# A change to a kernel

A Trainium2 kernel in Tile. Each change is traced through the code before it is run; then its result is given, and at the end why.

## The inputs

From the reference program:

~~~python
D_MODEL = 1024
BATCH = 1
SEQ = 512
DEPTH = 1
DEC_BATCH = 8
DEC_SEQ = 8
PAST_LEN = 1024
PAGE_SIZE = 128
N_HEADS_A = 4
HEAD_DIM_A = 128
WIDTH_A = N_HEADS_A * HEAD_DIM_A
N_HEADS_B = 8
HEAD_DIM_B = 64
WIDTH_B = N_HEADS_B * HEAD_DIM_B
MIX_WIDTH = WIDTH_A + WIDTH_B
CONV_WIDTH = 4
CONV_CH = 3 * WIDTH_A
DELTA_CHUNK = 64
DILATED_PATTERNS = ((128, 1), (512, 4), (2048, 16))
MAX_WINDOW = 2048
Q_BLOCK = 128
D_FF = 4 * D_MODEL
NORM_EPS = 1e-6
SPLIT_SIZES = (3 * WIDTH_A, WIDTH_A, N_HEADS_A, N_HEADS_A, WIDTH_B, WIDTH_B, WIDTH_B)
PROJ_COLS = sum(SPLIT_SIZES)
kernel_name = "hymba_gdn_dilated_swa_step"
_drawn_inputs = setup_inputs
def setup_inputs(seed: int = 0) -> dict:
    key = jax.random.key(seed)
    ks = jax.random.split(key, 20)
    wbuf = min(MAX_WINDOW, PAST_LEN)
    f32 = jnp.float32
    dt = jnp.exp(jax.random.uniform(ks[10], (DEPTH, N_HEADS_A), f32, np.log(1e-3), np.log(1e-1)))
    return {
        "x_prompt": jax.random.normal(ks[0], (BATCH, SEQ, D_MODEL), f32),
        "x_sample": jax.random.normal(ks[1], (DEC_BATCH, DEC_SEQ, D_MODEL), f32),
        "cache_swa_k": jax.random.normal(ks[2], (DEPTH, DEC_BATCH, wbuf, N_HEADS_B, HEAD_DIM_B), f32),
        "cache_swa_v": jax.random.normal(ks[3], (DEPTH, DEC_BATCH, wbuf, N_HEADS_B, HEAD_DIM_B), f32),
        "state_delta": 0.1 * jax.random.normal(ks[4], (DEPTH, DEC_BATCH, N_HEADS_A, HEAD_DIM_A, HEAD_DIM_A), f32),
        "state_conv": jax.random.normal(ks[5], (DEPTH, DEC_BATCH, CONV_WIDTH - 1, CONV_CH), f32),
        "norm1_g": 1.0 + 0.05 * jax.random.normal(ks[6], (DEPTH, D_MODEL), f32),
        "w_in": jax.random.normal(ks[7], (DEPTH, D_MODEL, PROJ_COLS), f32) * D_MODEL ** -0.5,
        "conv_w": jax.random.normal(ks[8], (DEPTH, CONV_WIDTH, CONV_CH), f32) * CONV_WIDTH ** -0.5,
        "a_log": jnp.log(jax.random.uniform(ks[9], (DEPTH, N_HEADS_A), f32, 1.0, 16.0)),
        "dt_bias": dt + jnp.log(-jnp.expm1(-dt)),
        "delta_norm_g": 1.0 + 0.05 * jax.random.normal(ks[11], (DEPTH, HEAD_DIM_A), f32),
        "q_norm_g": 1.0 + 0.05 * jax.random.normal(ks[12], (DEPTH, HEAD_DIM_B), f32),
        "k_norm_g": 1.0 + 0.05 * jax.random.normal(ks[13], (DEPTH, HEAD_DIM_B), f32),
        "w_o": jax.random.normal(ks[14], (DEPTH, MIX_WIDTH, D_MODEL), f32) * MIX_WIDTH ** -0.5,
        "norm2_g": 1.0 + 0.05 * jax.random.normal(ks[15], (DEPTH, D_MODEL), f32),
        "w_up": jax.random.normal(ks[16], (DEPTH, D_MODEL, D_FF), f32) * D_MODEL ** -0.5,
        "w_down": jax.random.normal(ks[17], (DEPTH, D_FF, D_MODEL), f32) * D_FF ** -0.5,
    }
def setup_inputs(seed=0):
    import zlib
    import numpy as np
    out = dict(_drawn_inputs(seed))
    spreads = {}
    factors = {'q_norm_g': 8.0, 'delta_norm_g': 2.756}
    for name, (base, spread) in spreads.items():
        noise = np.random.default_rng([zlib.crc32(name.encode()), seed]).standard_normal(out[name].shape)
        drawn = base * np.exp(spread * noise) if base else spread * noise
        out[name] = __import__('jax').numpy.asarray(drawn.astype(out[name].dtype))
    for name, factor in factors.items():
        out[name] = (out[name] * factor).astype(out[name].dtype)
    return out
~~~

## The kernel

This version passes the check below. Parts that the changes do not touch are left out, as marked.

~~~python
from collections import deque
from contextlib import ExitStack
import numpy as np
import concourse.bass as bass
import concourse.tile as tile
from concourse import mybir
from concourse._compat import with_exitstack
F32 = mybir.dt.float32
F32R = mybir.dt.float32r
AF = mybir.ActivationFunctionType
OP = mybir.AluOpType
AX = mybir.AxisListType
D, SEQ, NB, TS, PAST = 1024, 512, 8, 8, 1024
NT = SEQ + NB * TS
KT = D // 128
HA, DA, HB, DB = 4, 128, 8, 64
# ... lines 17 to 21 left out
TT = [(0, 128), (128, 128), (256, 128), (384, 128), (512, 64)]
PATTERNS = ((128, 1), (512, 4), (2048, 16))
KROWS = [r for r in range(512) if r % 16 < TS] + list(range(512, PAST))
NK = len(KROWS)
BS = 16
# ... lines 27 to 32 left out
def _consts():
# ... lines 34 to 37 left out
    par, h2, qi = (p // 16) % 2, (p // 8) % 2, p % 8
# ... lines 39 to 41 left out
    for bp in range(4):
# ... lines 43 to 60 left out
def _offsets():
    off, n = {}, {}
    for k, c in [(k, v.shape[1]) for k, v in _C.items()] + list(_PAR.items()):
        w = "cp" if k in _PAR else _GROUP.get(k, "c")
# ... lines 65 to 67 left out
_OFF, _NC = _offsets()
class Task:
    def __init__(self, gen, t, bias, fill):
        self.gen, self.t, self.bias, self.fill = gen, t, bias, fill
        self.e, self.cond, self.queue, self.fresh, self.marks = None, None, deque(), True, {}
class Flow:
    LAT = {("PE", "DVE"): 200, ("PE", "ACT"): 200, ("DVE", "ACT"): 200, ("DVE", "DVE"): 127,
           ("ACT", "ACT"): 0, ("PE", "PE"): 0, ("POOL", "POOL"): 100}
    TICK = 10240 / 3
    def __init__(self):
# ... lines 78 to 84 stand in the diff
        self.cur.fresh = False
    def do(self, fn):
        self.cur.queue.append((None, 0, fn, False, None))
    def at(self, t):
        c = self.cur
        self.do(lambda: setattr(c, "t", max(c.t, t)))
# ... lines 91 to 97 stand in the diff
        lat = 150 if e == "SP" else self.LAT.get((c.e, e), 140) if fresh or c.e != e else 0
        return max(self.free[e], c.t if c.fill or c.e is None else c.t + lat)
    def clock(self, s, cost, columns):
        w = int(s / self.TICK)
# ... lines 102 to 115 left out
        self.now = self.free[e] if c.fill else t
# ... lines 117 to 123 left out
    def advance(self, c):
        while True:
# ... lines 126 to 138 left out
            try:
                y = next(c.gen)
            except StopIteration:
                c.gen, y = None, None
            if callable(y):
                c.cond = y
            elif y:
                c.queue.append((None, 0, lambda y=y: setattr(c, "t", c.t + y), False, None))
    def run(self):
        while self.tasks:
            best, key = None, None
            n = -1
            while n != self.steps:
                n = self.steps
                for c in list(self.tasks):
                    if not (c.queue and c.queue[0][0]):
                        self.advance(c)
                self.tasks = [c for c in self.tasks if c.gen or c.queue]
# ... lines 157 to 164 stand in the diff
                return
            self.issue(best, at)
@with_exitstack
def hymba_step(ctx: ExitStack, tc: tile.TileContext, a):
    nc = tc.nc
    fl = Flow()
    done = set()
    PSUM = bass.MemoryType.PSUM
    cap, live, pools, home = {}, {}, {}, {}
    def klass(pool, name, n, uses):
        cap[name], pools[name], live[name] = n, pool, 0
        for u, m in uses.items():
            cap[u], live[u], home[u] = m, 0, name
    def get(use, shape, name, dt=F32):
        k = home[use]
        free = lambda: live[use] < cap[use] and live[k] < cap[k]
        while not free():
            yield free
        live[use] += 1
        live[k] += 1
        return pools[k].tile(shape, dt, name=name, tag=k, bufs=cap[k])
    def rel(*uses):
        def go():
            for u in uses:
                live[u] -= 1
                live[home[u]] -= 1
        fl.do(go)
    def sig(x):
        fl.do(lambda: done.add(x))
# ... lines 194 to 200 left out
    def mm(out, lhsT, rhs, start, stop, share=1):
        n = size(rhs) * (1 if rhs.dtype == F32R else 4)
        cost = max(n / 2.4 + 3, 108) if rhs.dtype == F32R else max(n / 2.4 + 4, 160 if n > 64 else 97)
        cost = cost if share == 1 else cost / share + 15
        fl.op("PE", (cost, n / share * lhsT.shape[0] / 128),
              lambda: nc.tensor.matmul(out, lhsT, rhs, start=start, stop=stop, skip_group_check=True))
    def tr(out, in_, k):
        fl.op("PE", (97, 230), lambda: nc.tensor.transpose(out, in_, ident[:k, :k]))
    def act(out, in_, func=AF.Copy, bias=0.0, scale=1.0, accum=None, mark=None, extra=0):
        cost = (51 if on_psum(in_) else 93) + size(in_) / 1.2 + extra
        cost += (93 if accum is not None else 0) + (93 if ap(bias) or ap(scale) else 0)
        fl.op("ACT", cost, lambda: nc.scalar.activation(out, in_, func, bias=bias, scale=scale,
                                                        accum_out=accum), mark)
# ... lines 214 to 216 left out
    def tt(out, x, y, op, mark=None):
        dve(lambda: nc.vector.tensor_tensor(out, x, y, op=op), out, x, mark=mark)
    def ts(out, x, s1, s2, op0, op1=None):
        k = {} if op1 is None else {"op1": op1}
        dve(lambda: nc.vector.tensor_scalar(out, x, s1, s2, op0=op0, **k), out, x, 61 if ap(s1) else 0, True)
# ... lines 222 to 224 left out
    def cp(out, x, mark=None):
        dve(lambda: nc.vector.tensor_copy(out, x), out, x, 0, True, mark)
# ... lines 227 to 240 left out
    def pool_set(out, v, mark=None):
        fl.op("POOL", 60 + size(out) / 0.96, lambda: nc.gpsimd.memset(out, v), mark)
    def pow_m_half(out, in_, n, mark=None):
        fl.op("POOL", 300 + 165 * n, lambda: nc.gpsimd.tensor_tensor(
            out, in_, neghalf[:in_.shape[0], :n], op=OP.pow), mark)
    def dma(dst, src, mark=None):
        fl.op("SP", 4 * size(dst) * dst.shape[0] / 360.0, lambda: nc.sync.dma_start(dst, src), mark)
    go_on = lambda t: None
    f = lambda t: t.bitcast(F32)
    cpool = ctx.enter_context(tc.tile_pool(name="consts", bufs=1))
    bpool = ctx.enter_context(tc.tile_pool(name="big", bufs=6))
    kpool = ctx.enter_context(tc.tile_pool(name="mid", bufs=13))
    upool = ctx.enter_context(tc.tile_pool(name="low", bufs=16))
    ppool = ctx.enter_context(tc.tile_pool(name="ps", bufs=8, space=PSUM))
    dram = ctx.enter_context(tc.tile_pool(name="dr", bufs=1, space=bass.MemoryType.DRAM))
# ... lines 256 to 263 stand in the diff
            next(get(use, shape, name, dt))
        except StopIteration as e:
            return e.value
# ... lines 267 to 273 stand in the diff
    items, chunk, ready = [], {}, {}
    for g, n, kk in GROUPS:
        for i in range(KT // kk):
            chunk[g, i] = len(items)
            items.append((a["w" + g][i], kk * n))
    for c in range(16):
        chunk["b", c] = len(items)
        items.append((a["wb"][c], 1024))
    for kh in (1, 0):
        for mp in range(4):
            chunk["o", mp, kh] = len(items)
            items.append((a["wo"][mp, kh], 1024))
# ... lines 286 to 289 left out
    for kind, c in order:
        for i in range(4):
            chunk[kind, c, i] = len(items)
            items.append((a["wu"][4 * c + i] if kind == "u" else a["wd"][c, i], 1024))
    raw = {}
    def load_w(i):
        src, cols = items[i]
        r = yield from get("wr", MID, "wr")
        dma(r[:, :cols], src, lambda t: raw.update({i: (r, t)}))
# ... lines 299 to 306 stand in the diff
        c = fl.cur
        fl.do(lambda: d.update({k: (v, c.t)}))
    def splitter():
        for i, (src, cols) in enumerate(items):
            yield lambda: i in raw
            r, t = raw.pop(i)
            h = yield from get("wh", MID, "wh", F32R)
            l = yield from get("wl", MID, "wl", F32R)
            fl.at(t)
            act(h[:, :cols], r[:, :cols])
            on_pool = chunk["b", 0] <= i < chunk["b", 15]
            (pool_tt if on_pool else tt)(l[:, :cols], r[:, :cols], f(h[:, :cols]), OP.subtract)
            mark(ready, i, (h, l))
            rel("wr")
    def take(i):
# ... lines 322 to 324 left out
        fl.at(t)
        return w
    xr = now("big", BIG, "xr")
    xh = now("big", BIG, "xh", F32R)
    xl = now("big", BIG, "xl", F32R)
    neghalf = ct([128, 8], "neghalf")
    var1 = ct([128, 5], "var1")
# ... lines 332 to 343 stand in the diff
        dma(ctile["cp"], a["cp"], go_on)
        for k in range(KT):
            dma(xr[:, k], a["xT"][:, k], lambda t, k=k: xt.update({k: t}))
# ... lines 347 to 358 stand in the diff
        acc = yield from get("st", [128, NT], "acc")
        sq = yield from get("st", [128, NT], "sq")
        xs2 = yield from get("k", [128, 1024], "xs2", F32R)
        xs2 = xs2.rearrange("p (k t) -> p k t", k=KT)
        for k in range(KT):
            yield lambda: k in xt
            fl.at(xt[k])
            g = C["g1"][:, k:k + 1]
# ... lines 367 to 369 left out
            for i, x in enumerate((xh, xl)):
                pool_cp(xs2[:, k, i * 64:(i + 1) * 64], f(x[:, k, 512:]), "xs")
            fl.do(lambda k=k, c=fl.cur: xk.update({("s", k): (0, c.marks["xs"])}))
        for k in range(KT):
            s = sq if k else acc
# ... lines 375 to 387 left out
    def token_sums(src):
        p = yield from get("x", [128, 5], "ssum")
        for t, (o, n) in enumerate(TT):
            mm(p[:n, t:t + 1], src[:, o:o + n], ones[:, 0:1], True, True)
        yield 0
        return p
    def moment(dst, p):
        for r0, r1, c0, c1 in ((0, 128, 0, 4), (0, 64, 4, 5)):
            ts(dst[r0:r1, c0:c1], p[r0:r1, c0:c1], 1.0 / D, EPS, OP.mult, OP.add)
    def row_bcast(dst, src):
        for t0, t1 in ((0, 4), (4, 5)):
            p = yield from get("x", [128, 512], "rowb")
            o0 = TT[t0][0]
            for t in range(t0, t1):
                o, n = TT[t]
                tr(p[:, o - o0:o - o0 + n], src[:n, t:t + 1].to_broadcast([n, 128]), n)
            w = min(512, NT - o0)
            act(dst[:, o0:o0 + w], p[:, :w])
            rel("x")
# ... lines 407 to 413 stand in the diff
        if g in ("q1", "k"):
            nat[g[0], t] = yield from get("nat", [128, 512], "nat")
        if g == "q2":
# ... lines 417 to 420 left out
        d = {"q1": lambda: nat["q", t][:, :260], "q2": lambda: nat["q", t][:, 260:],
             "k": lambda: nat["k", t], "v": lambda: vn[t]}[g]()
        parts = [(d, 0, n)] if g != "q2" else [(d, 0, 252), (ba[:, t], 252, 260)]
# ... lines 424 to 426 left out
        else:
            low = yield from get("sq", [64, 512], "low")
            act(low[:, :n], p[64:, :n])
            for d, c0, c1 in parts:
                tt(d[:64], p[:64, c0:c1], low[:, c0:c1], OP.add)
            if g == "v":
# ... lines 433 to 449 stand in the diff
            nch = KT // kk
            for i in range(nch):
                wh, wl = yield from take(chunk[g, i])
                for t, (o, m) in enumerate(TT):
                    if i == 0:
                        ps.append((yield from get("pa", [128, 512], "pa")))
                    for j in range(kk):
                        k = i * kk + j
                        if g == "q1":
                            w = ("s", k) if t == 4 else k
                            if w not in xk:
                                yield lambda: w in xk
                            fl.at(xk[w][1])
                        w_h, w_l = wh[:, j * n:(j + 1) * n], wl[:, j * n:(j + 1) * n]
                        if t < 4:
                            x_h, x_l = xh[:, k, o:o + m], xl[:, k, o:o + m]
                            mm(ps[t][:, :n], x_h, w_h, k == 0, False)
                            mm(ps[t][:, :n], x_h, w_l, False, False)
                            mm(ps[t][:, :n], x_l, w_h, False, k == KT - 1)
                        else:
                            mm(ps[t][:, :n], xs2[:, k], w_h, k == 0, False)
                            mm(ps[t][:, :n], xs2[:, k], w_l, False, k == KT - 1)
                        if j % 2:
                            yield 0
                    if i == nch - 1:
                        fl.spawn(take_a(g, t, n, ps[t]))
                rel("wh", "wl")
        rel("k")
        sig("proj_a")
    def qk_norm(w, t):
# ... lines 480 to 486 left out
        rel("sq")
        yield lambda: "rs1" in done
        ts(ss[:m, :8], ss[:m, :8], rq1[:m, t:t + 1], EPS, OP.mult, OP.add)
        pow_m_half(ss[:m, 8:], ss[:m, :8], 8)
        yield 0
        ts(ss[:m, 8:], ss[:m, 8:], rs1[:m, t:t + 1], None, OP.mult)
        x3 = x[:m].rearrange("p (h d) -> p h d", d=DB)
        tt(x3, x3, ss[:m, 8:, None].to_broadcast([m, 8, DB]), OP.mult)
        yield 0
        p = yield from get("pt", [128, 4, 128], "qkt")
        for i in range(4):
            tr(p[:, i, :m], x[:m, i * 128:(i + 1) * 128], m)
        rel("nat")
# ... lines 500 to 537 stand in the diff
        n = (i + 1) * 128
        rows = slice(0, 64), slice(64, 128)
        e = yield from get("ex", MID, "e")
        e = [e[:, h * 512:h * 512 + n] for h in range(2)]
        sm = small([128, 2, 4], "sm", 8)
        ps = []
        if u and ("s", u - 1) not in done:
            yield lambda: ("s", u - 1) in done
        for h in range(2):
            ps.append((yield from get("s", [128, 512], "sc")))
        sig(("s", u))
        for h in range(2):
            mm(ps[h][:, :n], qkT[rows[h], 0, p, i * 128:(i + 1) * 128], qkT[rows[h], 1, p, :n], True, True)
        yield 0
        for h in range(2):
            add_min(e[h], ps[h][:, :n], spb["t"][:, 512 - n:], sm[:, h, 0:1])
            rel("s")
            yield 0
        for h in range(2):
# ... lines 557 to 563 stand in the diff
            if u and ("x", u - 1) not in done:
                yield lambda: ("x", u - 1) in done
            pt = yield from get("pt", [128, 4, 128], "ptp")
# ... lines 567 to 575 stand in the diff
        yield 0
# ... lines 577 to 590 stand in the diff
            o = pvs.pop(p).rearrange("p a b -> p (a b)")
            act(mh, o)
            tt(ml, o, f(mh), OP.subtract)
            rel("pv")
            sig(("attn", p))
    kvq = []
    def kv_loader():
        for q in range(48):
            bp, r = divmod(q, 12)
            kind, r = divmod(r, 6)
            par, pc = divmod(r, 3)
            x = yield from get("kv", MID, "kv")
# ... lines 603 to 613 stand in the diff
            yield lambda: len(kvq) > used
            fl.at(kvq[used][1])
            return kvq[used][0].rearrange("p (a k) -> p a k", a=a_)
        for bp in range(4):
            s1 = yield from get("sp", [128, 512], "s1")
            s2 = yield from get("sp", [128, 320], "s2")
            for par in range(2):
                for pc in range(3):
                    x = yield from piece(4)
                    for p in range(4):
                        r = slice(p * 32, p * 32 + 32)
                        dst = s1[r, pc * 256:pc * 256 + 256] if pc < 2 else s2[r, :256]
                        mm(dst, qbd[:, p, 2 * bp + par], x[:, p], par == 0 and pc in (0, 2), False, 4)
                    used += 1
                    rel("kv")
                    yield 0
                for p in range(4):
# ... lines 631 to 637 stand in the diff
            tt(sm[:, 2:3], sm[:, 0:1], sm[:, 1:2], OP.min)
            yield 0
# ... lines 640 to 646 stand in the diff
                tr(p1[:, j], e[:, j * 128:(j + 1) * 128], 128)
            p2 = yield from get("sp", [128, 3, 128], "pts2")
            for j in range(2):
                tr(p2[:, j], e[:, 512 + j * 128:640 + j * 128], 128)
            tr(p2[:64, 2], e[:, NK:], 128)
            rel("es")
            yield 0
            act(x[:, :4], p1)
            cp(x[:, 4:6], p2[:, :2])
            cp(x[:64, 6], p2[:64, 2])
            rel("sp", "sp")
            o = yield from get("sp", [128, 2, 128], "os")
            for par in range(2):
# ... lines 660 to 678 left out
            pt = yield from get("sp", [128, 128], "ocT")
# ... lines 680 to 693 left out
    def gemm(wh, wl, x_h, x_l, nk, stride, off, after, need=None):
        for hf, (c0, c1) in enumerate(HALF):
            p = yield from get("g", [128, 288], "pg")
            for j in range(nk):
                s = slice(j * stride + off, j * stride + off + 128)
                if need and need(j, hf) not in done:
                    yield lambda: need(j, hf) in done
                mm(p, wh[:, s], x_h[:, j, c0:c1], j == 0, False)
                mm(p, wh[:, s], x_l[:, j, c0:c1], False, False)
                mm(p, wl[:, s], x_h[:, j, c0:c1], False, j == nk - 1)
                yield 0
            fl.spawn(after(hf, p))
    def proj_b():
        yield lambda: "proj_a" in done
        cap["wr"] = 2
        sil["qk"] = yield from get("big", [128, 8, NT], "silqk")
        sil["vz"] = yield from get("big", [128, 8, NT], "silvz")
        for c in range(16):
            wh, wl = yield from take(chunk["b", c])
# ... lines 713 to 722 stand in the diff
        sig("proj_b")
    def dest(kind, h):
        if kind < 2:
            return sil["qk"][:, 2 * h + kind]
# ... lines 727 to 730 left out
    def conv_in(c, hf, p, u):
        yield lambda: "rbc" in done
        if hf == 0:
            tt(u[:, 3:291], p, rbc[:, :288], OP.mult)
        else:
            tt(u[:, 291:515], p[:, :224], rbc[:, 288:512], OP.mult)
            tt(smp(u)[:, :, 3:], by8(p[:, 224:]), by8(rbc[:, 512:]), OP.mult)
            sig(("u", c))
        rel("g")
    def conv(c, u, y):
        h, kind = divmod(c, 3)
        ct_ = kind * HA + h
        us = smp(u)
        pool_set(u[:, 0:3], 0.0)
        act(us[:, :, 0:3], cvs[:, ct_].rearrange("p (b t) -> p b t", t=3))
        yield lambda: ("u", c) in done
        w = C["cw"][:, ct_ * 4:ct_ * 4 + 4]
        act(y[:, :600], u[:, 0:600], scale=w[:, 0:1])
        for i in range(1, 4):
            yield 0
            stt(y[:, :600], u[:, i:i + 600], w[:, i:i + 1], y[:, :600], OP.mult, OP.add)
        pool_cp(cvo[:, ct_, 0:3], u[:, 512:515], "cvo")
        pool_cp(cvo[:, ct_, 3:].rearrange("p (b t) -> p b t", t=3), us[:, :, 8:], "cvo")
        yield 0
        act(u[:, :600], y[:, :600], AF.Tanh, scale=0.5)
        yield 0
        d = dest(kind, h)
        stt(d[:, :512], u[:, :512], 1.0, y[:, :512], OP.add, OP.mult)
        stt(by8(d[:, 512:]), smp(u)[:, :, :8], 1.0, smp(y)[:, :, :8], OP.add, OP.mult)
        rel("cv", "cv")
        sig(("conv", kind, h))
# ... lines 762 to 768 left out
    def gate(h, y):
        yield lambda: ("z", h) in done
        d = dest(3, h)
        act(y[:, :NT], d, AF.Tanh, scale=0.5)
        yield 0
        stt(d, y[:, :NT], 1.0, d, OP.add, OP.mult)
        rel("cv")
        sig(("gate", h))
# ... lines 777 to 791 left out
        act(t0, t0, AF.Ln, bias=1.0, extra=2600)
# ... lines 793 to 843 left out
    kd, L, Vb, Tm, U, AT, S = ([None] * HA for _ in range(7))
    dx = {}
# ... lines 846 to 850 left out
    def head_decay(h):
        yield lambda: "decay" in done
        E = yield from get("E", [128, NT], "E")
# ... lines 854 to 856 left out
        ps = yield from get("x", [64, 64], "pgs")
# ... lines 858 to 869 left out
    def head_scores(h):
        yield lambda: all(("conv", i, h) in done for i in range(2)) and ("E", h) in done
        qT, kT = sil["qk"][:, 2 * h], sil["qk"][:, 2 * h + 1]
# ... lines 873 to 877 left out
        sb = yield from get("d", [64, 2, 64], "sb")
# ... lines 879 to 897 left out
        fl.join("rk")
        tt(brk[:, h], bet[:, :, h], rk[:, h], OP.mult)
        tt(s1[:, h], brk[:, h], rk[:, h], OP.mult)
        for c in range(4):
            stt(E4[:, c], kk[:, c], s1[:, h, c:c + 1], E4[:, c], OP.mult, OP.mult)
        stt(E1, sb[:, 0], s1[:64, h, 4:5], E1, OP.mult, OP.mult)
        yield 0
        dma(dap(dl, [[128, 128], [129 * 128, 4], [1, 128]], h * 4 * 129 * 128), E4, "dl")
        dma(dap(sl, [[64, 64], [1, 64]], h * 65 * 64), E1, go_on)
        rel("d", "d", "d", "E")
        fl.do(lambda c=fl.cur: dlt.append(c.marks["dl"]))
        sig(("L", h))
        yield 0
        pool_tt(at4, at4, C["mu"][:, None, :].to_broadcast([128, 4, 128]), OP.mult)
        pool_tt(AT[h][:64, 512:], AT[h][:64, 512:], C["mus"][:64], OP.mult)
        stt(s2n[:, h], s1[:, h], -1.0, eG[:, :, h], OP.mult, OP.mult)
        ts(sv[:, h], brk[:, h], 0.5, None, OP.mult)
# ... lines 915 to 921 stand in the diff
        yield lambda: "S" in spb
        dx["qv"] = yield from get("k", MID, "qv")
        for h in range(HA):
            kd[h] = chunks(big0[:, h * 640:(h + 1) * 640])
            L[h] = chunks(big0[:, 2560 + h * 512:3072 + h * 512])
            Vb[h] = dx["VB"][:, :, h]
            Tm[h] = chunks(big1[:, 2560 + h * 512:3072 + h * 512])
            U[h] = chunks(sil["vz"][:, h, :512])
            S[h] = spb["S"][:, h * 128:(h + 1) * 128]
        sig("C")
        for h in range(HA):
            yield lambda: ("L", h) in done
            dma(L[h], dap(dl, [[128, 128], [129 * 128, 4], [1, 128]], h * 4 * 129 * 128), "Lr")
        fl.join("Lr")
        sig("Lr")
    def head_tokens(h):
        yield lambda: "C" in done and ("at", h) in done and ("conv", 2, h) in done
        yield lambda: h == 0 or ("vt", h - 1) in done
        qT, kT, vT = sil["qk"][:, 2 * h], sil["qk"][:, 2 * h + 1], sil["vz"][:, h]
# ... lines 941 to 1001 left out
    def sub_prompt():
# ... lines 1003 to 1007 left out
        yield lambda: all(("L", h) in done for h in range(HA))
# ... lines 1009 to 1011 left out
        dma(dap(dT, blocks), T, "dT")
        dma(dap(dU, blocks), Ut, "dT")
        rel("u", "u")
        yield lambda: "C" in done
        for h in range(HA):
            full = [[128, 128], [129 * 128, 4], [1, 128]]
            fl.join("dT")
            dma(Tm[h], dap(dT, full, h * 4 * 129 * 128), go_on)
        for h in range(HA):
# ... lines 1021 to 1027 stand in the diff
        for _ in range(2):
            y = yield from get("k", MID, "Y")
            pool_set(y[:, :1024], 0.0)
            fl.do(lambda y=y: YS.append(y))
        yield lambda: all(("U", h) in done for h in range(HA))
        rel("k", "k")
    def levels(h):
        yield lambda: "Lr" in done and YS
        while not YS:
            yield lambda: YS
        ys = YS.pop()
        fl.at(ut[h])
        flat = lambda x: x.rearrange("p c d -> p (c d)")
        T, Uf, Tf = Tm[h], flat(U[h]), flat(Tm[h])
        for s in (16, 32, 64):
            blk = lambda x, o: x.rearrange("p (n o s) -> p n o s", o=2, s=s)[:, :, o, :]
            py = yield from get("d", [128, 4, 64], "py")
            for c in range(4):
                mm(py[:, c], L[h][:, c], blk(U[h][:, c], 1), True, True)
            yield 0
            ym = C[f"ym{s}"]
            n = 64 // s
            if s < 64:
                y0 = 0 if s == 16 else 512
                Y = chunks(ys[:, y0:y0 + 512])
                tt(blk(ys[:, y0:y0 + 512], 1).rearrange("p (c n) s -> p c n s", c=4),
                   py.rearrange("p c (n s) -> p c n s", s=s),
                   ym.rearrange("p (n s) -> p n s", s=s)[:, None].to_broadcast([128, 4, n, s]), OP.mult)
            else:
                Y = yield from get("t", [128, 4, 64], "Y64")
                tt(Y, py, ym[:, None, :].to_broadcast([128, 4, 64]), OP.mult)
            rel("d")
            yield 0
            pu = yield from get("d", [128, 2, 4, 64], "pu")
            for c in range(4):
                mm(pu[:, 0, c], T[:, c], blk(Y[:, c], 1) if s < 64 else Y[:, c], True, True)
            if s < 64:
                for c in range(4):
                    mm(pu[:, 1, c], Y[:, c], blk(T[:, c], 0), True, True)
            else:
                rel("t")
            yield 0
            for i, x in enumerate((Uf, Tf)[:2 if s < 64 else 1]):
                d = blk(x, 1 - i)
                tt(d, d, pu[:, i].rearrange("p c (n s) -> p (c n) s", s=s), OP.subtract)
            rel("d")
            yield 0
        fl.do(lambda: YS.append(ys))
        sig(("U", h))
# ... lines 1077 to 1081 left out
    def chain(h):
        yield lambda: ("U", h) in done and ("vb", h) in done
        qT, kT = sil["qk"][:, 2 * h], sil["qk"][:, 2 * h + 1]
        qs, vv = (dx["qv"][:, i + h * 128:i + h * 128 + 128] for i in (0, 512))
        for c in range(4):
# ... lines 1087 to 1100 left out
            mm(p[:, 3], kd[h][:, c], vv, False, False)
            mm(p[:, 0], AT[h][:, s], vv, True, True)
            yield 0
            if c:
                stt(S[h], S[h], eGL[:, c, h:h + 1], p[:, 3], OP.mult, OP.add)
                tt(o, p[:, 0], qs, OP.add, "o")
            else:
                cp(S[h], p[:, 3])
                cp(o, p[:, 0], "o")
            fl.spawn(chain_end(c, h))
            yield 0
        dma(a["delta_prompt"][h], S[h])
        sig(("chain", h))
    def sample_start():
        yield lambda: "C" in done
# ... lines 1116 to 1133 stand in the diff
        dma(SO, a["sd"][:, h], "so")
        SO = SO.rearrange("p (b v) -> p b v", b=NB)
        for x, o in ((kT, 0), (qT, 64)):
            d = bass.AP(tensor=kq.tensor, offset=kq.offset + o, ap=[kq.ap[0], [136, NB], [1, TS]])
            cp(d, by8(x))
        yield 0
        fl.join("so")
        p = yield from get("d", [128, 4, 128], "cs")
        for b in range(NB):
            mm(p[:, 0], kq[:, b], SO[:, b], b == 0, b == NB - 1)
        sig(("cs", h))
        o = Vb[h][:64, 4]
        if h:
            yield lambda: ("sn", h - 1) in done
# ... lines 1148 to 1150 left out
        pool_tt(SO, SO, eGLs[:, :, h:h + 1].to_broadcast([128, NB, 128]), OP.mult, "so")
        yield 0
        mm(p[:64, 2], Us[:, h], o, True, True)
        yield 0
        act(vv, p[:64, 2])
        yield 0
        mm(p[:64, 3], AT[h][:64, 512:], vv, True, True)
        yield 0
        stt(o, qs, eG[:64, 4, h:h + 1], p[:64, 3], OP.mult, OP.add)
# ... lines 1160 to 1172 stand in the diff
            rel("d")
        sig(("sn", h))
        dma(a["delta_sample"][:, h], SO)
        rel("so")
    def head_out(c):
        n = 128 if c < 4 else 64
        yield lambda: all(("o", c, h) in done and ("tq", h) in done for h in range(HA)) and "moa" in dx
        moa = dx["moa"]
        o = dx["VB"][:, c]
# ... lines 1182 to 1186 left out
        tt(m[:n], o[:n], ro[:n, c, :, None].to_broadcast([n, HA, 128]), OP.mult)
# ... lines 1188 to 1192 left out
        cols = slice(c * 128, c * 128 + n)
# ... lines 1194 to 1196 left out
        tt(moa[:, 1, :, cols], m[:, :, :n], f(moa[:, 0, :, cols]), OP.subtract)
        rel("t")
        sig(("out", c))
    def after_front():
        yield lambda: all(("conv", k, h) in done and ("gate", h) in done for k in range(3) for h in range(HA))
# ... lines 1202 to 1212 stand in the diff
        rel("k", "k", "u", "u", "u", "u", "u", "big", "big")
        yield lambda: all(("out", c) in done for c in range(5))
        rel("big")
        cap.update(g=6, wr=4, wh=3, wl=3)
        sig("delta")
    h1, hx, st2, rest = [None] * KT, {}, {}, {}
    R2 = ct([128, 5], "R2")
    nc.gpsimd.memset(R2, 1.0)
    def load_res():
        yield lambda: "prompt_attn" in done
        for m in range(KT):
            x = yield from get("h1", [128, NT], "h1")
            dma(x, a["xT"][:, m], lambda t, m=m: rest.update({m: t}))
            h1[m] = x
# ... lines 1227 to 1254 left out
    def proj_o():
        yield lambda: "prompt_attn" in done and "sample_attn" in done
        for kh in (1, 0):
            if kh:
                x = mob["t"]
            else:
                yield lambda: "delta" in done
                x = dx["moa"]
                hx["h"] = yield from get("big", BIG, "h1h", F32R)
                hx["l"] = yield from get("big", BIG, "h1l", F32R)
                st2["acc"] = yield from get("u", [128, NT], "acc2")
                st2["R"] = yield from get("u", [128, NT], "R2b")
            for mp in range(4):
                wh, wl = yield from take(chunk["o", mp, kh])
                for j in range(2):
                    after = lambda hf, p, m=2 * mp + j: after_o(m, hf, p, kh == 0)
                    yield from gemm(wh, wl, x[:, 0], x[:, 1], 4, 256, j * 128, after)
                rel("wh", "wl")
        rel("big", "big")
        sig("proj_o")
# ... lines 1275 to 1284 left out
    def relu2(c, i, hf, p):
        yield lambda: "R2b" in done
        c0, c1 = HALF[hf]
        rq = yield from get("rq", [128, 2, 288], "rq")
# ... lines 1289 to 1304 left out
    def mlp_gemm():
        yield lambda: "proj_o" in done
        for kind, c in order:
            if kind == "u":
                hid[c] = yield from get("big", [128, 2, 4, NT], "hid", F32R)
            for i in range(4):
                wh, wl = yield from take(chunk[kind, c, i])
                if kind == "u":
                    need = (lambda j, hf: ("h1", j, hf)) if c == 0 else None
                    yield from gemm(wh, wl, hx["h"], hx["l"], KT, 128, 0, lambda hf, p: relu2(c, i, hf, p), need=need)
                else:
                    if i == 0:
                        yield lambda: all(("hid", c, q, hf) in done for q in range(4) for hf in range(2))
                    for j in range(2):
                        after = lambda hf, p, m=2 * i + j: add_down(m, hf, p, c == 7)
                        yield from gemm(wh, wl, hid[c][:, 0], hid[c][:, 1], 4, 256, j * 128, after)
# ... lines 1321 to 1338 stand in the diff
    for h in range(HA):
        fl.add(head_decay(h))
    fl.add(delta_start())
# ... lines 1342 to 1347 left out
    fl.add(sample_end())
    fl.add(prompt_attn())
    fl.add(after_attn())
# ... lines 1351 to 1364 stand in the diff
def _layout(i):
    g = {k: np.asarray(v) for k, v in i.items()}
    x = np.concatenate([g["x_prompt"].reshape(SEQ, D), g["x_sample"].reshape(NB * TS, D)])
    d = {"xT": x.T.reshape(KT, 128, NT).transpose(1, 0, 2)}
    rep = lambda v, n: np.broadcast_to(v.reshape(1, -1), (n, v.size))
    par = {
# ... lines 1371 to 1376 left out
    par.update(_C)
    for w in _NC:
        d[w] = np.concatenate([par[k] for k in _OFF if _OFF[k][0] == w], axis=1)
# ... lines 1380 to 1397 left out
    cv = g["cache_swa_v"][0][:, KROWS].reshape(NB, 3, 2, 128, 512)
# ... lines 1399 to 1407 left out
def kernel(**inputs):
# ... lines 1409 to 1425 left out
    cv = r["conv"]
# ... lines 1427 to 1437 left out
~~~

## The check

Each version is built for the chip and then run in the instruction-level simulator with its race detector on. The run must end, and the outputs must be finite and agree with the reference within bounds. A version can fail by a data race, a semaphore race, a deadlock, NaN or inf, wrong values, a read of memory that it has not written, or a refusal by the build. The simulator fills memory that was never written with NaN and refuses most reads of bytes that still belong to an earlier tile. Tile gives a tile its slot at its first write; tiles of one tag take their slots in the order in which the code first writes them, while other ready work may be reordered; a deadlock over slots is found when the kernel is built.

## Change 1, to the kernel above

~~~diff
--- before.py
+++ after.py
@@ -78,7 +78,8 @@
         self.free = dict.fromkeys(("PE", "ACT", "DVE", "POOL", "SP", "DMA"), 0.0)
         self.tasks, self.cur, self.now, self.steps = [], None, 0.0, 0
         self.win = [0, 0.0, False]
-    def add(self, gen, bias=0.0, fill=False):
+        self.biases = {None: 0, "fill": 60}
+    def add(self, gen, bias=None, fill=False):
         self.tasks.append(Task(gen, self.now, bias, fill))
     def op(self, e, cost, emit, mark=None):
         self.cur.queue.append((e, cost, emit, self.cur.fresh, mark))
@@ -91,7 +92,7 @@
     def join(self, mark):
         c = self.cur
         self.do(lambda: setattr(c, "t", max(c.t, c.marks[mark])))
-    def spawn(self, gen, bias=0.0):
+    def spawn(self, gen, bias=None):
         self.do(lambda: self.add(gen, bias))
     def start(self, c):
         e, _, _, fresh, _ = c.queue[0]
@@ -157,8 +158,9 @@
             for c in self.tasks:
                 if c.queue:
                     s = self.start(c)
-                    if best is None or s + c.bias < key:
-                        best, key, at = c, s + c.bias, s
+                    bias = self.biases[c.bias]
+                    if best is None or s + bias < key:
+                        best, key, at = c, s + bias, s
             if best is None:
                 assert not self.tasks, [(c.gen.__name__, c.gen.gi_frame.f_lineno,
                                          c.cond.__code__.co_firstlineno) for c in self.tasks]
@@ -256,8 +258,8 @@
     ctx.enter_context(tc.manual_schedule())
     klass(bpool, "B", 6, {"big": 6})
     WR = 3
-    klass(kpool, "K", 13, {"wr": WR, "wh": 2, "wl": 2, "kv": 3, "es": 2, "so": 2, "ex": 3, "k": 13})
-    klass(upool, "U", 16, {"st": 2, "nat": 7, "sq": 2, "cv": 4, "E": 1, "e": 4, "t": 3, "h1": 8, "rq": 4, "u": 16})
+    klass(kpool, "K", 13, {"wr": WR, "wh": 2, "wl": 2, "kv": 3, "es": 2, "so": 2, "ex": 3, "k": 13, "e": 2})
+    klass(upool, "U", 16, {"st": 2, "nat": 7, "sq": 2, "cv": 4, "E": 1, "t": 3, "h1": 8, "rq": 4, "u": 16})
     klass(ppool, "P", 8, {"pa": 7, "x": 2, "g": 3, "s": 2, "sp": 3, "pt": 2, "pv": 1, "d": 3})
     def now(use, shape, name, dt=F32):
         try:
@@ -267,7 +269,7 @@
         raise AssertionError(name)
     BIG, MID, ROW = [128, KT, NT], [128, 1040], [128, 612]
     ct = lambda shape, name, dt=F32: cpool.tile(shape, dt, name=name, tag=name, bufs=1)
-    ctile = {"cp": ct([128, _NC["cp"]], "cp"), "c": ct([128, _NC["c"]], "c"), "cs": now("k", MID, "cs")}
+    ctile = {"cp": ct([128, _NC["cp"]], "cp"), "c": ct([128, _NC["c"]], "c")}
     C = {k: ctile[w][:, o:o + n] for k, (w, o, n) in _OFF.items() if w in ctile}
     ident, ones = C["ident"], C["ones"]
     GROUPS = (("q1", 260, 2), ("q2", 260, 4), ("k", 512, 2), ("v", 512, 2))
@@ -299,8 +301,9 @@
     def loader():
         yield lambda: "x" in done
         for i in range(3, len(items)):
-            if i == chunk["o", 1, 1]:
-                yield lambda: "prompt_attn" in done or all(("U", h) in done for h in range(HA))
+            if i == chunk["o", 0, 1]:
+                yield lambda: "kv" in done
+                cap["wr"] = 2
             yield from load_w(i)
             yield 0
     def mark(d, k, v):
@@ -332,12 +335,11 @@
     rs1, rq1 = ct([128, 5], "rs1"), ct([128, 5], "rq1")
     rbc = now("u", [128, NT], "rbc")
     ba = ct([128, 5, 8], "ba")
-    qbd = now("k", [128, 4, NB, 32], "qbd")
     gq8, dgh = ct([128, 1], "gq8"), ct([128, 1], "dgh")
     cvt = now("u", ROW, "cv")
     cvs = cvt[:, :288].rearrange("p (c t) -> p c t", c=12)
     cvo = cvt[:, 288:].rearrange("p (c t) -> p c t", c=12)
-    for t_, v in ((neghalf, -0.5), (var1, 1.0), (ba, 0.0), (qbd, 0.0)):
+    for t_, v in ((neghalf, -0.5), (var1, 1.0), (ba, 0.0)):
         nc.gpsimd.memset(t_, v)
     xt, xk = {}, {}
     def load_x():
@@ -347,12 +349,11 @@
             if k % 2 == 0 and k < 6:
                 yield from load_w(k // 2)
         sig("x")
-        for d, s in ((ctile["c"], "c"), (cvs, "cvs"), (ctile["cs"][:, :_NC["cs"]], "cs")):
+        for d, s in ((ctile["c"], "c"), (cvs, "cvs")):
             yield 3000
             dma(d, a[s], go_on)
         yield 3000
-        for s in ("c", "cs"):
-            sig(s)
+        sig("c")
     xs2 = None
     def prep_x():
         nonlocal xs2
@@ -407,7 +408,6 @@
     nat = {}
     small = lambda shape, name, n=4: cpool.tile(shape, F32, name=name, tag=name, bufs=n)
     vn = [now("u", [m, 512], f"vn{t}") for t, (o, m) in enumerate(TT)]
-    dv = dram.tile([SEQ, 512], F32, name="dv")
     qkT = now("big", [128, 2, 4, NT], "qkT")
     def take_a(g, t, n, p):
         o, m = TT[t]
@@ -433,17 +433,13 @@
                 ts(vn[t], vn[t], sc, None, OP.mult)
             rel("sq")
         rel("pa")
-        sig((g, t))
+        if g != "k":
+            sig((g, t))
         if g in ("q2", "k"):
             yield from qk_norm(g[0], t)
         elif g == "v":
             yield 500
-            if t < 4:
-                dma(dv[o:o + m], vn[t])
-                rel("u")
-            else:
-                dma(a["v_sample"], vn[t])
-            sig(("vd", t))
+            dma(a["v_prompt"][o:o + m] if t < 4 else a["v_sample"], vn[t])
     def proj_a():
         for g, n, kk in GROUPS:
             ps = []
@@ -500,38 +496,23 @@
         act(qkT[:, 0 if w == "q" else 1, :, o:o + m], p[:, :, :m], scale=gq8 if w == "q" else C["gk"])
         rel("pt")
         sig((w, t))
-        if w == "k" and t == 4:
-            sig("kTs")
-        if w == "q" and t == 4:
-            for par in range(2):
-                for h2 in range(2):
-                    r = slice(h2 * 64, h2 * 64 + 64)
-                    c = par * 16 + h2 * 8
-                    for b in range(par, NB, 2):
-                        cp(qbd[r, :, b, c:c + 8], qkT[r, 0, :, 512 + b * 8:520 + b * 8])
-                    yield 0
-            sig("qbd")
     def store_k():
-        yield lambda: "C" in done
+        yield lambda: all(("k", t) in done for t in range(5))
         dma(a["kT"], qkT[:, 1])
-        sig("kT")
     units = [(p, i) for p in range(4) for i in range(4)]
     mob, pvs, spb = {}, {}, {}
-    live["unit"] = 0
+    live["unit"] = live["ud"] = 0
+    NU, NS = 3, 16
     def prompt_attn():
-        yield lambda: all((w, t) in done for w in "qk" for t in range(4)) and "sample_attn" in done
+        yield lambda: all((w, t) in done for w in "qkv" for t in range(4))
+        mob["t"] = yield from get("big", [128, 2, 4, NT], "mob", F32R)
         spb["S"] = yield from get("k", MID, "spb")
         spb["t"] = spb["S"][:, 512:1024]
-        dma(spb["t"], a["cf"], go_on)
-        for t in range(4):
-            vn[t] = yield from get("u", [128, 512], "vp")
-            dma(vn[t], dv[TT[t][0]:TT[t][0] + 128], "vp")
-        fl.join("vp")
-        sig("vp")
+        dma(spb["t"], a["cf"])
         for n in range(len(units)):
-            yield lambda: live["unit"] < 3
+            yield lambda: live["unit"] < NU
             live["unit"] += 1
-            fl.spawn(unit(n), BU)
+            fl.spawn(unit(n), "unit")
             yield 0
     def unit(u):
         p, i = units[u]
@@ -557,7 +538,7 @@
             act(e[h], e[h], AF.Exp, sm[:, h, 0:1], -1.0, sm[:, h, 1:2])
         yield 0
         recip(sm[:, :, 2:3], sm[:, :, 1:2])
-        xs = []
+        eT = yield from get("e", [128, 2, 4, 128], "eT")
         for h in range(2):
             ts(e[h], e[h], sm[:, h, 2:3], None, OP.mult)
             yield 0
@@ -567,9 +548,7 @@
             for j in range(i + 1):
                 tr(pt[:, j], e[h][:, j * 128:(j + 1) * 128], 128)
             yield 0
-            x = yield from get("e", [128, 4, 128], "eT")
-            xs.append(x)
-            act(x[:, :i + 1], pt[:, :i + 1])
+            act(eT[:, h, :i + 1], pt[:, :i + 1])
             rel("pt")
         rel("ex")
         sig(("x", u))
@@ -577,14 +556,13 @@
         yield lambda: u == 0 or ("pv", u - 1) in done
         if i == 0:
             pvs[p] = yield from get("pv", [128, 4, 128], "pv")
-            yield lambda: "vp" in done
         for j in range(i + 1):
             for h in range(2):
                 mm(pvs[p][rows[h], i], vn[j][:, (2 * p + h) * 64:(2 * p + h + 1) * 64],
-                   xs[h][:, j], i == 0 and j == 0, False, 2)
+                   eT[:, h, j], i == 0 and j == 0, False, 2)
         sig(("pv", u))
-        rel("e", "e")
-        fl.do(lambda: live.update(unit=live["unit"] - 1))
+        rel("e")
+        fl.do(lambda: live.update(unit=live["unit"] - 1, ud=live["ud"] + 1))
         if i == 3:
             yield 0
             mh, ml = mob["t"][:, 0, p, :512], mob["t"][:, 1, p, :512]
@@ -603,11 +581,26 @@
             x = x[:, :1024]
             dma(x, a["cv" if kind else "ck"][2 * bp + par, pc], lambda t, x=x: kvq.append((x, t)))
             yield 0
-    sbt = ctile["cs"][:, _OFF["sb"][1]:_OFF["sb"][1] + NK + 64]
+        sig("kv")
     def sample_attn():
-        yield lambda: "qbd" in done and "kTs" in done and "cs" in done
-        mob["t"] = yield from get("big", [128, 2, 4, NT], "mob", F32R)
+        yield lambda: live["ud"] >= NS and all((w, 4) in done for w in "qkv")
+        cs = yield from get("k", MID, "cs")
+        dma(cs[:, :_NC["cs"]], a["cs"], "cs")
+        sb, sbn, msel = (cs[:, _OFF[k][1]:_OFF[k][1] + _OFF[k][2]] for k in ("sb", "sbn", "msel"))
+        sbt = cs[:, _OFF["sb"][1]:_OFF["sb"][1] + NK + 64]
+        qbd = yield from get("k", [128, 4, NB, 32], "qbd")
+        pool_set(qbd, 0.0)
         fl.spawn(kv_loader())
+        yield 0
+        for par in range(2):
+            for h2 in range(2):
+                r = slice(h2 * 64, h2 * 64 + 64)
+                c = par * 16 + h2 * 8
+                for b in range(par, NB, 2):
+                    cp(qbd[r, :, b, c:c + 8], qkT[r, 0, :, 512 + b * 8:520 + b * 8], go_on)
+                yield 0
+        yield 200
+        fl.join("cs")
         mh, ml = mob["t"][:, 0], mob["t"][:, 1]
         used = 0
         def piece(a_):
@@ -631,7 +624,7 @@
                     mm(s2[p * 32:p * 32 + 32, 256:320], qbd[:, p, 2 * bp + par], qkT[:, 1, p, 512:], False, False, 4)
             e = yield from get("es", [128, 832], "es")
             sm = small([128, 12], "sms")
-            cp(sbt[:, NK:], C["sbn"][:, bp * 64:bp * 64 + 64])
+            cp(sbt[:, NK:], sbn[:, bp * 64:bp * 64 + 64])
             add_min(e[:, :512], s1, sbt[:, :512], sm[:, 0:1])
             add_min(e[:, 512:], s2, sbt[:, 512:], sm[:, 1:2])
             rel("sp", "sp")
@@ -640,7 +633,7 @@
             act(e, e, AF.Exp, sm[:, 2:3], -1.0, sm[:, 3:4])
             yield 0
             recip(sm[:, 4:5], sm[:, 3:4])
-            ts(sm[:, 5:9], C["msel"], sm[:, 4:5], None, OP.mult)
+            ts(sm[:, 5:9], msel, sm[:, 4:5], None, OP.mult)
             x = yield from get("es", [128, 7, 128], "eTs")
             p1 = yield from get("sp", [128, 4, 128], "pts1")
             for j in range(4):
@@ -713,10 +706,10 @@
             y = yield from get("cv", ROW, "y")
             if c < 12:
                 u = yield from get("cv", ROW, "u")
-                fl.spawn(conv(c, u, y), BC)
+                fl.spawn(conv(c, u, y), "conv")
                 yield from gemm(wh, wl, xh, xl, KT, 128, 0, lambda hf, p: conv_in(c, hf, p, u))
             else:
-                fl.spawn(gate(c - 12, y), BC)
+                fl.spawn(gate(c - 12, y), "conv")
                 yield from gemm(wh, wl, xh, xl, KT, 128, 0, lambda hf, p: gate_in(c - 12, hf, p))
             rel("wh", "wl")
         rel("big", "big")
@@ -915,7 +908,8 @@
         sig(("at", h))
     def delta_start():
         yield lambda: "proj_b" in done
-        cap.update(g=2, d=5, wr=2)
+        cap.update(g=2, d=5)
+        fl.biases.update(unit=0)
         big0 = yield from get("big", [128, 4608], "big0")
         big1 = yield from get("big", [128, 4608], "big1")
         dx["VB"] = big1[:, :2560].rearrange("p (c h d) -> p c h d", c=5, h=HA)
@@ -1021,7 +1015,7 @@
             if ("vt", h) not in done:
                 yield lambda: ("vt", h) in done
             dma(U[h], dap(dU, full, h * 4 * 129 * 128), lambda t, h=h: ut.update({h: t}))
-            fl.spawn(levels(h), BL)
+            fl.spawn(levels(h), "levels")
     YS, ut = [], {}
     def ybufs():
         yield lambda: "C" in done
@@ -1116,18 +1110,16 @@
         kq = yield from get("k", MID, "kq")
         dx["kq"] = kq[:, :1024].rearrange("p (b c) -> p b c", b=NB)
         pool_set(kq[:, :1024], 0.0)
-        vbd = yield from get("k", MID, "vbd")
-        dx["vbd"] = vbd[:64, :1024].rearrange("p (b v) -> p b v", b=NB)
         sig("ss")
     def sample_end():
-        yield lambda: ("sn", HA - 1) in done
-        rel("k", "k")
+        yield lambda: ("cs", HA - 1) in done
+        rel("k")
     def chain_sample(h):
         yield lambda: "ss" in done and "Us" in done and ("vs", h) in done
         if h:
             yield lambda: ("cs", h - 1) in done
         qT, kT = sil["qk"][:, 2 * h, 512:], sil["qk"][:, 2 * h + 1, 512:]
-        kq, vbd, Us = dx["kq"], dx["vbd"], dx["Us"]
+        kq, Us = dx["kq"], dx["Us"]
         qs, vv = dx["smp"][:, :128], dx["smp"][:, 128:256]
         SO = yield from get("so", MID, "so")
         SO = SO[:, :1024]
@@ -1160,13 +1152,15 @@
         rel("d")
         act(qs, o, AF.Square, accum=sso[:64, 4, h:h + 1])
         sig(("o", 4, h))
-        tt(vbd, vv[:, None, :].to_broadcast([64, NB, 128]),
-           C["oh8"][:64, :, None].to_broadcast([64, NB, 128]), OP.mult)
-        yield 0
         fl.join("so")
         for i in range(2):
+            vbd = yield from get("t", [64, 4, 128], "vbd")
+            tt(vbd, vv[:, None, :].to_broadcast([64, 4, 128]),
+               C["oh8"][:64, 4 * i:4 * i + 4, None].to_broadcast([64, 4, 128]), OP.mult)
+            yield 0
             ps = yield from get("d", [128, 512], "sn")
-            mm(ps, kd[h][:64, 4], vbd[:, 4 * i:4 * i + 4], True, True)
+            mm(ps, kd[h][:64, 4], vbd, True, True)
+            rel("t")
             yield 0
             d = SO[:, 4 * i:4 * i + 4]
             tt(d, d, ps.rearrange("p (b v) -> p b v", b=4), OP.add)
@@ -1202,11 +1196,11 @@
         dma(a["conv"], cvo)
         rel("u", "u")
     def after_attn():
-        yield lambda: all(("attn", p) in done for p in range(4)) and "kT" in done
-        for t in range(4):
-            dma(a["v_prompt"][TT[t][0]:TT[t][0] + 128], vn[t])
-        rel("u", "u", "u", "u", "big")
+        yield lambda: all(("attn", p) in done for p in range(4))
+        rel("u", "u", "u", "u")
         sig("prompt_attn")
+        yield lambda: "sample_attn" in done
+        rel("big")
         dx["moa"] = yield from get("big", [128, 2, 4, NT], "moa", F32R)
     def after_delta():
         yield lambda: all(("chain", h) in done and ("sn", h) in done for h in range(HA))
@@ -1321,18 +1315,18 @@
                 rel("wh", "wl")
             if kind == "d":
                 rel("big")
-    BU, BC, BS, BL, BA = 0, 0, 0, 0, 0
+    fl.biases.update(unit=0, conv=0, cs=0, levels=0, attn=0)
     fl.add(load_x())
     fl.add(loader())
     fl.add(splitter())
     fl.add(prep_x())
     fl.add(gains())
-    fl.add(proj_a(), 60, True)
+    fl.add(proj_a(), "fill", True)
     fl.add(store_k())
-    fl.add(sample_attn(), BA)
+    fl.add(sample_attn(), "attn")
     fl.add(decay())
     fl.add(zero_fill())
-    fl.add(proj_b(), 60, True)
+    fl.add(proj_b(), "fill", True)
     fl.add(after_front())
     for h in range(HA):
         fl.add(head_scores(h))
@@ -1351,14 +1345,14 @@
     for h in range(HA):
         fl.add(chain(h))
     for h in range(HA):
-        fl.add(chain_sample(h), BS)
+        fl.add(chain_sample(h), "cs")
     for c in (4, 0, 1, 2, 3):
         fl.add(head_out(c))
     fl.add(after_delta())
     fl.add(load_res())
-    fl.add(proj_o(), 60, True)
+    fl.add(proj_o(), "fill", True)
     fl.add(stats2())
-    fl.add(mlp_gemm(), 60, True)
+    fl.add(mlp_gemm(), "fill", True)
     fl.run()
 def _c(x):
     return np.ascontiguousarray(x)
~~~

### Trace

1. Hunks in order.
 - `biases` dict: `add`/`spawn` default to None, and `run` looks up `self.biases[c.bias]`.
 - `klass`: use `e` moves from U (cap 4) to K (cap 2).
 - `ctile` loses `cs`. The loader gate moves to `chunk["o", 0, 1]` and waits for `"kv"`.
 - Resident `qbd` and its memset go, as do the `"cs"` load and signal.
 - `dv` goes. `take_a` stores v to `a["v_prompt"]`, no longer releases `vn`, and no longer signals `("k", t)`.
 - `qk_norm` loses the `kTs`/`qbd` work. `store_k` waits on the k tiles.
 - `prompt_attn` runs before `sample_attn` and takes `mob`. Units use one `eT` of [128,2,4,128].
 - `sample_attn` waits for 16 units, then gets and fills `cs` and `qbd`.
 - `delta_start` cap change. `vbd` becomes two [64,4,128] tiles of use `t`. `sample_end` and `after_attn` release differently.

2. Biases. The keys used are None, "fill", "unit", "conv", "cs", "levels" and "attn". `{None: 0, "fill": 60}` plus `fl.biases.update(unit=0, conv=0, cs=0, levels=0, attn=0)` covers all of them before `fl.run()`. Calls in left-out lines cannot be judged.

3. Signal `("k", t)`. Before, `take_a` set it ahead of `qk_norm`. Now only `sig((w, t))` after the `act(qkT...)` sets it. `prompt_attn` and `store_k` therefore see k only once its writer is queued, and Tile orders the reads after that write.

4. vn. Are the values that units read the right ones? `vn[j]` is finished in `take_a` before `sig((g, t))`, and `prompt_attn` waits on all of "qkv" for t<4. Previously the same bytes went out to `dv` and came back. The output DMA reads `vn[t]` before the four `u` releases in `after_attn`. The slot is reused only after its accessors, by Tile's release.

5. eT. Two heads × 4 × 128 = 1024 columns fit a 1040-column K slot. `act(eT[:, h, :i + 1], ...)` writes j=0..i and PV reads `eT[:, h, j]` for the same j. Unit i=0 touches one block, i=3 all four; nothing unwritten is read.

6. e slots. Could units u+1 and u+2 take both `e` slots while u lacks one, and then wait on `("x", u)`? Scores are serialised by `("s", u - 1)`, and each unit needs both `s` banks (cap 2), which u frees only after its `add_min`. Unit u's exps are queued before those of u+1, and equal start times go to the earlier task because the comparison is `<`. `get("e")` follows the exps directly. Two overtakings would be needed; one leaves a slot for u.

7. K count with units during `proj_b`: wr 3, wh 2, wl 2, spb 1, ex 3, e 2 = 13, exactly the pool, with xs2 released at `proj_a`'s end. In the delta phase the loader is parked at `("o", 0, 1)`, so weights drain. spb, qv, kq, Y×2, so×2, ex 3 and e 2 make 12.

8. K count with `sample_attn`: cs and qbd 2, kv 3, es 2. With spb, qv, kq, Y×2 and so×2 that is 14 against 13. The second `es` may wait while kv holds three. Y is released after all `("U", h)`, kq after `("cs", 3)`, and so after each head. In the printed lines none of these waits on `sample_attn`, so the wait is temporary. Beside `proj_b`'s weights, 6+1+2+3+1 = 13 also stalls the second `es` until a weight slot frees. `proj_b` ends without `sample_attn`, provided it obtains its U slots.

9. The loader waits for `"kv"`, signalled after the 48th kv DMA. That loader is spawned by `sample_attn`, whose entry needs units and q/k/v only, all fed by earlier weights. No cycle here.

10. B count: qkT, mob, silqk, silvz, xh, xl = 6. After `proj_b`, big0 and big1 replace xh and xl. moa needs qkT released, after `sample_attn`. `head_out` waits for `moa`; `sample_attn` waits for no `head_out`. Closed, with xr's release in a left-out line.

11. U count. `load_res` fires on `"prompt_attn"`, now possibly inside `proj_b`, and takes 8 `h1`. With vn[4], rbc and cvt that is 11. The five `u` released in `after_delta` look like four AT tiles plus one other, but their gets are left out. Conv needs two `cv`: 11+4+2 = 17 > 16. If all eight h1 come early and vn[4] stays held, `proj_b` could stop holding `y` without `u`. vn[4]'s release is left out; if it follows `sample_attn`, these come to 10+4+2 = 16, not counting `E`, `t` and the two `u` of `sub_prompt`. `proj_b` precedes `load_res` in the task list, so a waiting `proj_b` gets a freed slot before `load_res` does, unless a task that stands between them in the list frees it. The cycle is possible, not shown.

12. cs data. `sb, sbn, msel` take offsets from `_OFF`, and NK = 256+512 = 768. Tile's read-after-write orders the DMA ahead of the reads. The group table is left out, so whether `C` loses another name cannot be seen. qbd is zeroed by `pool_set` and then filled by `cp` from qkT after `("q", 4)`; both accesses lie in SBUF, legal for GpSimd and Vector. `mob["t"]` exists because `prompt_attn` set it before any unit ran.

13. vbd. [64,4,128] is 512 columns, within the U width of 612. The product is 64 partitions × 512 fp32, one PSUM bank of 2 KiB, as the Trainium skill allows for one matmul output. It is written before `mm(ps, kd[h][:64, 4], vbd, True, True)`, and `oh8` is sliced 4i:4i+4 to match the heads in `d`. `rel("t")` comes after the matmul is queued. `levels` can hold `d` wanting `t` and vice versa, but three `t` and five `d` exceed the tasks that could block each other.

14. kq. `sample_end` frees it after the last `mm(p[:, 0], kq[:, b], ...)` is queued. One `k` is released for one got.

15. Weighing. No certain fault in data, order or operands appears. The one live risk is slot deadlock at build, from `load_res` taking U slots early (step 11), tightened by the full K pool. The riskiest new access is the PV read of long-lived `vn[j]`, closed by the `("v", t)` wait and the later release in `after_attn`. A pass is forecast, with deadlock as the main alternative.

Verdict before the run: it passes the check (chance of passing: 60 in 100).

### Result

The version passed the check.

## Why change 1 passed

A near version read memory that it had not written, or went out of bounds:

~~~text
RuntimeError: Attempt to read data for sbuf tensor qkT_96 (id: 25) accessed memory that's partially uninitialized
~~~

From that version to this one:

~~~diff
--- before.py
+++ after.py
@@ -434,5 +434,6 @@
             rel("sq")
         rel("pa")
-        sig((g, t))
+        if g != "k":
+            sig((g, t))
         if g in ("q2", "k"):
             yield from qk_norm(g[0], t)
@@ -583,5 +584,5 @@
         sig("kv")
     def sample_attn():
-        yield lambda: live["ud"] >= NS
+        yield lambda: live["ud"] >= NS and all((w, 4) in done for w in "qkv")
         cs = yield from get("k", MID, "cs")
         dma(cs[:, :_NC["cs"]], a["cs"], "cs")
~~~

The place most easily broken is the meaning of `("k", t)` for qkT. `take_a` runs with g = "k", and `qk_norm` signals `sig((w, t))` with w = "k", so both could set the same name. `q1`, `q2` and `v` do not collide with a `qk_norm` name. The line `if g != "k":` leaves the only signal after `act(qkT[...])`, so `store_k`'s `dma(a["kT"], qkT[:, 1])` and the units' `qkT[rows[h], 1, p, :n]` are emitted after the writes.

The near version set `("k", t)` in `take_a`, before `qk_norm` had queued that `act`. Its run stopped with `qkT_96` "partially uninitialized". The message names the tensor, not the reader; likely it is `store_k`, which then waits for nothing more, or a unit's score matmul.

Its `sample_attn` also waited on units alone, which cover tiles 0 to 3. The added `all((w, 4) in done for w in "qkv")` orders its reads of columns 512 onward. Whether that gap alone fails is not run.

Before the change the early signal was harmless: `store_k` waited for `"C"`, and `prompt_attn` for `"sample_attn"`, which needed `"kTs"` and `"qbd"`, set after the writes of tile 4. In the printed lines no signal set after the write covered k tiles 0 to 3; the long wait hid that.

The rule comes from the code and message: Tile orders a read only after writes already emitted.

On a chip. No chip run of this version is shown, and a pass in the simulator leaves that open.

The trace in hindsight. The forecast was right. Step 3 decided it, and step 12 closed the sample-side q read by `("q", 4)`; it does not name the k read `qkT[:, 1, p, 512:]`, which `("k", 4)` guards.

False: step 7, "wr 3 ... = 13, exactly the pool": `proj_b` opens with `cap["wr"] = 2`, so the steady count is 2+2+2+1+3+2 = 12; step 8's six weight slots use the right cap. Step 13, "the heads in `d`": the axis of `SO` cut at 4i is batch, `b=NB`. Step 13 also gives the matmul output 64 partitions: `ps` is `[128, 512]`, and 64 is the contraction size; the fit in one bank is unchanged.

Step 13's closing count, "three `t` and five `d` exceed the tasks", was asserted without a list. Step 11 rested on left-out releases and on when `load_res` fires; step 10 on xr's left-out release. The pass shows that this build meets no slot deadlock from steps 8, 11 or 13.

To carry over. When a change removes later waits that hid an early signal, check each remaining signal name for a second setter, and check that the one waited on is queued after the last write of the tile it guards.
